# A change to a kernel

A Trainium2 kernel in raw Bass. Each change is traced through the code before it is run; then its result is given, and at the end why.

## The inputs

From the reference program:

~~~python
D_MODEL = 1024
BATCH = 1
SEQ = 256
DEPTH = 1
N_MEM = 256
SC_WIDTH = D_MODEL
SC_KERNEL = 3
CF_WIDTH = D_MODEL
CF_KERNEL = 31
XA_HEADS = 4
XA_HEAD_DIM = D_MODEL // XA_HEADS
PEER_HEADS = 8
PEER_NKEYS = 128
PEER_TOPK = 16
PEER_QDIM = 256
PEER_HALF = PEER_QDIM // 2
PEER_EXPERTS = PEER_NKEYS * PEER_NKEYS
PEER_CHUNK = 128
IN_COLS = 3 * SC_WIDTH + 2 * CF_WIDTH + 2 * D_MODEL
EPS = 1e-6
N_HEADS_A = 8
N_KV_A = 2
HEAD_DIM_A = 64
WINDOW = 128
BLOCK = 128
N_HEADS_B = 8
QK_NOPE = 64
QK_ROPE = 32
V_DIM_B = 64
Q_LORA = 256
KV_LORA = 128
ROPE_THETA = 10000.0
D_FF = 4 * D_MODEL
WIDTH_A = N_HEADS_A * HEAD_DIM_A
WIDTH_B = N_HEADS_B * V_DIM_B
KV_WIDTH_A = N_KV_A * HEAD_DIM_A
Q_HEAD_B = QK_NOPE + QK_ROPE
KV_HEAD_B = QK_NOPE + V_DIM_B
SPLITS = (D_MODEL, D_MODEL, WIDTH_A, KV_WIDTH_A, KV_WIDTH_A, Q_LORA, KV_LORA, QK_ROPE)
D_IN = int(sum(SPLITS))
SPLIT_IDX = tuple(int(i) for i in np.cumsum(SPLITS)[:-1])
_drawn_inputs = setup_inputs
def setup_inputs(seed=0):
    out = dict(first_inputs(seed))
    for name, value in second_inputs(seed + 1).items():
        if name != "x":
            out[name + "_2"] = value
    return out
def setup_inputs(seed=0):
    import zlib
    import numpy as np
    out = dict(_drawn_inputs(seed))
    spreads = {}
    factors = {'cf_b_pw1': 2.769,
     'cf_ln_g': 2.745,
     'cf_ln_b': 2.704,
     'norm_xa_g': 5.932,
     'norm_mem_g': 4.809,
     'q_a_norm_2': 7.439,
     'kv_a_norm_2': 4.657,
     'post_norm_mix_2': 3.743,
     'pre_norm_mlp_2': 12.825,
     'post_norm_mlp_2': 16.539,
     'sinks_2': 5.993}
    for name, (base, spread) in spreads.items():
        noise = np.random.default_rng([zlib.crc32(name.encode()), seed]).standard_normal(out[name].shape)
        drawn = base * np.exp(spread * noise) if base else spread * noise
        out[name] = __import__('jax').numpy.asarray(drawn.astype(out[name].dtype))
    for name, factor in factors.items():
        out[name] = (out[name] * factor).astype(out[name].dtype)
    return out
~~~

## The kernel

This version passes the check below. Parts that the changes do not touch are left out, as marked.

~~~python
from contextlib import ExitStack
import concourse.bass as bass
from concourse import mybir
F32, F32R, BF16 = mybir.dt.float32, mybir.dt.float32r, mybir.dt.bfloat16
I32, U32 = mybir.dt.int32, mybir.dt.uint32
ALU = mybir.AluOpType
ACT = mybir.ActivationFunctionType
AX = mybir.AxisListType.X
P = 128
SEQ = 256
D = 1024
DT = D // P
NC = SEQ // P
EPS = 1e-6
SCK, CFK = 3, 31
XH, XHD = 4, 256
PH, NKEYS, TOPK = 8, 128, 16
HA, HDA, KVA = 8, 64, 2
HB, NOPE, ROPE = 8, 64, 32
QHB, KVHB = NOPE + ROPE, 128
# ... lines 21 to 39 left out
VEC_AT, NVEC = {}, 0
# ... lines 41 to 44 left out
CONST_AT, NCONST = {}, 0
# ... lines 46 to 48 left out
def plan():
    p = []
    def add(weight, blocks, name, per, engine, first=0):
        for n, b in enumerate(blocks):
            p.append((weight, b, [(name, first + n * per + j) for j in range(per)], engine))
    def other(name, n, engine, first=0):
        p.append((None, 0, [(name, first + i) for i in range(n)], engine))
# ... lines 56 to 70 left out
    other("xpv", XH, "dve")
    add("w_xo", range(4), "xo", 2, "dve")
    for pair in range(PAIRS):
        add("w_peer_q", [2 * pair, 2 * pair + 1], "pq", 2, "act", 4 * pair)
        other("score", NC, "act", NC * pair)
        if pair == 0:
            other("htok", 4, "act")
    other("yt", 4, "dve")
    p.append(("w_in_2", 10, [("ka", 0), ("va", 0), ("va", 1)], "act"))
    add("w_in_2", [11], "cq", 2, "act")
    p.append(("w_in_2_tail", 0, [("ckv", 0), ("kr", 0)], "act"))
    add("w_in_2", [8, 9], "qa", 2, "act")
# ... lines 83 to 92 stand in the diff
    add("w_o_b_2", range(2), "ob", 4, "dve")
    add("w_out_2", range(4), "wo", 2, "act")
    for half in range(2):
# ... lines 96 to 98 left out
PLAN = plan()
LOADS = [(weight, b) for weight, b, _, _ in PLAN if weight]
LOAD_AT = {key: i for i, key in enumerate(LOADS)}
TILES = [(name, i, engine) for _, _, tiles, engine in PLAN for name, i in tiles]
TILE_AT = {(name, i): t for t, (name, i, _) in enumerate(TILES)}
LAST_TILE = [TILE_AT[tiles[-1]] for weight, _, tiles, _ in PLAN if weight]
LOAD_OF = {tile: LOAD_AT[weight, b] for weight, b, tiles, _ in PLAN if weight for tile in tiles}
FREE_ORDER = []
_seen = {"act": 0, "dve": 0}
for _, _, _e in TILES:
    _seen[_e] += 1
# ... lines 110 to 121 stand in the diff
         ("mix2", 8), ("kv_a", 1), ("q_a", 2), ("post_mix", 8), ("mlp", 8), ("post_mlp", 8)]
SQUARES = [(name, k) for name, k in NORMS if name != "ln_mean"]
ROOTS = [name for name, _ in NORMS if name != "ln_mean"]
NORM_AT = {name: i for i, (name, _) in enumerate(NORMS)}
NORMED = {}
_n = 0
for _name, _k in NORMS:
    if _name not in ("ln_mean", "xa", "mlp"):
        _n += _k
        NORMED[_name] = _n
SPLITS = {"h1": (8, 0, 0, None), "mem": (8, 1, 0, None), "sc": (8, 0, 0, ("gcf", 7)), "pw": (8, 1, 0, ("v", 7)),
          "merge": (8, 0, 0, ("sc", 7)), "xa": (8, 1, 0, ("pw", 7)), "o": (8, 0, 0, ("mix", 7)),
          "peer": (8, 1, 0, ("q", 7)), "h2": (8, 0, 0, ("xo", 7)), "kv": (1, 1, 0, ("pq", 15)),
          "q": (2, 1, 1, ("pq", 15)), "oa": (4, 1, 0, ("qb", 7)), "ob": (4, 1, 4, ("qb", 7)),
# ... lines 136 to 139 left out
for _name, (_k, _, _, _) in SPLITS.items():
# ... lines 141 to 144 left out
    return sum(n for _, n in SQUARES[:ROOTS.index(name)]) + k + 1
def split_count(name, k):
    return SPLIT_ENDS[name] - SPLITS[name][0] + k + 1
UNITS = [("x", h) for h in range(XH)] + [("a", h) for h in range(HA)] + [("b", h) for h in range(HB)]
PV_TILES = {"x": "xpv", "a": "apv", "b": "bpv"}
PHASES = [range(0, XH), range(XH, len(UNITS))]
U2 = NC * SEQ
def two_blocks(nc, T):
    ctx = ExitStack()
    with ctx:
        def sem(name):
            return ctx.enter_context(nc.semaphore(name))
        def sb(name, words, dt=F32):
            return ctx.enter_context(nc.sbuf_tensor(name, [P, words], dt))
        W = DT * SEQ
        CFW, CXW = CFK - 1 + SEQ, SCK - 1 + SEQ
# ... lines 161 to 163 left out
        x_hi = [sb("x_hi_a", W, F32R), sb("x_hi_b", W, F32R)]
        x_lo = [sb("x_lo_a", W, F32R), sb("x_lo_b", W, F32R)]
        vec = sb("vec", NVEC)
        const = sb("const", NCONST)
        subkeys = sb("subkeys", 2 * NKEYS)
        x_res = sb("x_res", W)
        h_norm = sb("h_norm", W)
# ... lines 171 to 218 left out
        (gate_a, gate_b, q_a, k_a, v_a, c_q, c_kv, k_r, q_b, k_b, v_b, o_a) = shared(
            ("gate_a", W, F32), ("gate_b", W, F32), ("q_a", 4 * SEQ, F32), ("k_a", KVA * SEQ, F32),
            ("v_a", NC * P, F32), ("c_q", 2 * SEQ, F32), ("c_kv", SEQ, F32), ("k_r", SEQ, F32),
            ("q_b", HB * SEQ, F32), ("k_b", HB * SEQ, F32), ("v_b", NC * D, F32), ("o_a", 4 * SEQ, F32))
# ... lines 223 to 229 left out
        STAT, SCORE, TRANS = psum[4], psum[5:7], (psum[7], psum[4])
        Y_ACC = psum[5:7]
        def v(name, i=0, n=1):
            at = VEC_AT[name] + i
            return vec[:, at:at + n]
# ... lines 235 to 239 left out
        def ct(buf, i, width=SEQ):
            return buf[:, i * width:(i + 1) * width]
# ... lines 242 to 246 left out
        x_hi_ready = sem("x_hi_ready")
        x_lo_ready = sem("x_lo_ready")
        relu_ready = sem("relu_ready")
        hid_ready = sem("hid_ready")
        vec_landed = sem("vec_landed")
        const_landed = sem("const_landed")
# ... lines 253 to 256 left out
        out_stored = sem("out_stored")
        filled = sem("filled")
        acc_ready = sem("acc_ready")
        acc_freed = {"act": sem("acc_freed_by_act"), "dve": sem("acc_freed_by_dve")}
        squared = sem("squared")
        stat_ready = sem("stat_ready")
# ... lines 263 to 269 stand in the diff
        rope_arg = sem("rope_arg")
        rope_ready = sem("rope_ready")
        cf_ready = sem("cf_ready")
        merged = sem("merged")
        residual_added = sem("residual_added")
# ... lines 275 to 302 left out
        def done(ins, s, n=1):
            ins.then_inc(s, n)
            key = id(s)
            counts[key] = counts.get(key, 0) + n
            return s, counts[key]
        def wait_drained(eng, name, i):
            engine, n = FREE_ORDER[TILE_AT[name, i]]
            eng.wait_ge(acc_freed[engine], n)
        def wait_tile(eng, name, i):
            eng.wait_ge(acc_ready, TILE_AT[name, i] + 1)
# ... lines 313 to 315 left out
        def w_lo_split(eng, api, i):
            eng.wait_ge(w_hi_ready, i + 1)
            if i >= RING:
                eng.wait_ge(acc_ready, LAST_TILE[i - RING] + 1)
            api.tensor_tensor(ring(w_lo, i), ring(raw, i), ring(w_hi, i).bitcast(F32),
                              ALU.subtract).then_inc(w_lo_ready[LO_BY[i][0]], 1)
        block = ctx.enter_context(nc.Block())
        @block.sync
        def _(sp):
            sp.dma_start(x_res[:].rearrange("p (t s) -> p t s", t=DT),
                         T["x_t"].rearrange("(t p) s -> p t s", p=P)).then_inc(x_landed, 16)
            def load(i):
                name, b = LOADS[i]
                if i >= RING:
# ... lines 330 to 337 stand in the diff
                         T["mem_t"].rearrange("(t p) s -> p t s", p=P)).then_inc(mem_landed, 16)
            sp.dma_start(pos_i, T["positions_2"].to_broadcast([P, SEQ])).then_inc(pos_landed, 16)
            sp.dma_start(pos_ci[:], T["positions_col"]).then_inc(pos_landed, 16)
# ... lines 341 to 350 stand in the diff
            g.memset(mean_d[:], 1.0 / D).then_inc(filled, 1)
            g.memset(mean_q[:], 1.0 / 256).then_inc(filled, 1)
            g.memset(mean_kv[:], 1.0 / 128).then_inc(filled, 1)
            g.memset(zeros[:], 0.0).then_inc(filled, 1)
            g.memset(cf_in[:].rearrange("p (t s) -> p t s", t=DT)[:, :, 0:CFK - 1], 0.0).then_inc(filled, 1)
            g.memset(cx_in[:].rearrange("p (t s) -> p t s", t=DT)[:, :, 0:SCK - 1], 0.0).then_inc(filled, 1)
            g.memset(eps[:], EPS).then_inc(filled, 1)
            n_lo = [0]
            def subtract_to(last):
                while n_lo[0] <= min(last, len(LOADS) - 1):
# ... lines 361 to 363 left out
            subtract_to(BEFORE_GATHERS)
            def gathers(step, stage_at, u_head, v_head):
# ... lines 366 to 369 left out
                pool.wait_ge(staged, step * 2 + (u_head is not None) if v_head is not None else 1)
# ... lines 371 to 396 left out
            for u in range(XH, XH + HA):
                _, h = UNITS[u]
# ... lines 399 to 401 left out
                g.tensor_scalar(ct(alibi, u % 2, U2), dist[:], -float(2.0 ** (-(h + 1.0) * 8.0 / HA)), None,
                                ALU.mult).then_inc(alibi_scaled, 1)
# ... lines 404 to 407 left out
        def _(pe):
            tile = [0]
            def open_tile(name, i):
                t = tile[0]
                assert TILE_AT[name, i] == t, (name, i, t)
                if t >= 4:
                    engine, n = FREE_ORDER[t - 4]
                    pe.wait_ge(acc_freed[engine], n)
                tile[0] += 1
                return ACC[t % 4]
# ... lines 418 to 422 left out
            def halves(x, k, cols=slice(0, SEQ)):
                _, pair, first, _ = SPLITS[x]
                pe.wait_ge(x_lo_ready, split_count(x, k))
# ... lines 426 to 431 left out
            def linear(name, which, wname, b, x, kt, cols, lo=0, rows=P, first_k=0, after=None):
                w = slot(wname, b)
                for j, i in enumerate(which):
# ... lines 435 to 439 left out
                    mm.then_inc(acc_ready, 1)
# ... lines 441 to 466 left out
            def attention(units, beside=lambda i: None):
                units = list(units)
                for i in range(len(units) + 3):
# ... lines 470 to 500 left out
                    if i >= 3:
# ... lines 502 to 505 left out
                        out = open_tile(PV_TILES[kind], h)
                        if kind == "x":
                            parts = [(ct(out, d), v_mem, D, h * XHD + d * P, P) for d in range(2)]
                        elif kind == "a":
                            r = slice(HDA * (h % 2), HDA * (h % 2) + HDA)
                            parts = [(out[r, 0:SEQ], v_a, P, (h // 4) * HDA, HDA)]
                        else:
                            r = slice(NOPE * (h % 2), NOPE * (h % 2) + NOPE)
                            parts = [(out[r, 0:SEQ], v_b, D, h * KVHB + NOPE, NOPE)]
                        for dst, values, row, at, width in parts:
                            for m in range(2):
                                mm = nc.tensor.matmul(dst, values[:, m * row + at:m * row + at + width], ct(pt, m),
                                                      start=(m == 0), stop=(m == 1))
# ... lines 519 to 525 stand in the diff
                linear("a", range(2 * b, 2 * b + 2), "w_in", 12 + b, "h1", DT, 256)
                if b == 1:
                    stat_sq("mem")
            for b in range(4):
                for name, first in (("c", 4), ("x", 8), ("b", 0)):
                    linear(name, range(2 * b, 2 * b + 2), "w_in", first + b, "h1", DT, 256)
            for name, first in (("gsc", 20), ("gcf", 24)):
                for b in range(4):
                    linear(name, range(2 * b, 2 * b + 2), "w_in", first + b, "h1", DT, 256)
            layer("k", "w_kv", "mem")
            for b in range(4):
                w = slot("w_kv", 4 + b)
                for c in range(NC):
                    out = open_tile("v", NC * b + c)
                    for k in range(DT):
                        mm = three(out[:, 0:256], halves("mem", k, slice(c * P, (c + 1) * P)),
                                   [half[:, k * 256:(k + 1) * 256] for half in w], k == 0, k == DT - 1)
                    mm.then_inc(acc_ready, 1)
            stat("ln_mean", lambda k: pe.wait_ge(cf_ready, k + 1), cf_acc)
            for b in range(4):
                linear("sc", range(2 * b, 2 * b + 2), "sc_w_out", b, "sc", DT, 256)
                if b == 1:
                    stat_sq("ln_var")
            layer("pw", "cf_w_pw2", "pw")
# ... lines 550 to 555 stand in the diff
                for b in (2 * pair, 2 * pair + 1):
                    linear("pq", range(2 * b, 2 * b + 2), "w_peer_q", b, "peer", DT, 256)
                if pair == 0:
                    pe.wait_ge(subkeys_landed, 16)
                wait_drained(pe, "pq", 4 * pair + 3)
                for c in range(NC):
                    out = open_tile("score", NC * pair + c)
                    for j in range(4):
                        mm = nc.tensor.matmul(out[:, j * P:(j + 1) * P], ct(q_peer, 4 * pair + j)[:, c * P:(c + 1) * P],
                                              subkeys[:, (j % 2) * NKEYS:(j % 2 + 1) * NKEYS], start=True, stop=True)
                    mm.then_inc(acc_ready, 1)
                for n in range(4 if pair == 0 else 0):
                    c, half = divmod(n, 2)
                    out = open_tile("htok", n)
# ... lines 570 to 572 left out
                    mm.then_inc(acc_ready, 1)
# ... lines 574 to 589 left out
            for c in range(NC):
# ... lines 591 to 597 left out
                for half in range(2):
# ... lines 599 to 602 left out
                    mm.then_inc(acc_ready, 1)
# ... lines 604 to 607 left out
            for c in range(NC):
# ... lines 609 to 612 left out
                mm.then_inc(acc_ready, 1)
# ... lines 614 to 621 left out
            for h in range(HB):
                out = open_tile("kn", h)
                three(out[0:NOPE, 0:SEQ], [half[:, h * KVHB:h * KVHB + NOPE] for half in w], halves("kv", 0),
                      True, True).then_inc(acc_ready, 1)
            for c in range(NC):
                for part in range(2):
                    out = open_tile("vb", 2 * c + part)
                    three(out[:, :], halves("kv", 0, slice(c * P, (c + 1) * P)),
                          [half[:, part * 512:(part + 1) * 512] for half in w], True, True).then_inc(acc_ready, 1)
            rot = k_of("rot")[NOPE:QHB, 0:QHB]
            wait_drained(pe, "kr", 0)
            out = open_tile("krot", 0)
            nc.tensor.matmul(out[0:QHB, 0:SEQ], rot, k_r[NOPE:QHB, :], start=True, stop=True).then_inc(acc_ready, 1)
            w = slot("w_q_b_2", 0)
            for h in range(HB):
                out = open_tile("qb", h)
                for k in range(2):
# ... lines 639 to 655 stand in the diff
            layer("wo", "w_out_2", "wo", after=stat_after("post_mix"))
            for half in range(2):
                for b in range(8):
                    if (half, b) == (0, 1):
                        stat_sq("mlp")
                    linear("up", range(FH * half + 2 * b, FH * half + 2 * b + 2), "w_up_2", 8 * half + b, "mlp", DT, 256)
# ... lines 662 to 666 left out
        def _(act):
            s = nc.scalar
            def square(name, ready, src):
                for k in range(dict(NORMS)[name]):
                    square_tile(name, k, ready, src)
            def square_tile(name, k, ready, src):
                if k == 0 and ROOTS.index(name):
# ... lines 674 to 685 stand in the diff
            n_hi = [0]
            def ahead(name, i):
                if (name, i) in LOAD_OF:
                    round_to(LOAD_OF[name, i] + LEAD)
            def round_to(last):
                while n_hi[0] <= min(last, len(LOADS) - 1):
                    i = n_hi[0]
                    act.wait_ge(raw_landed[i % RING], 16 * (i // RING + 1))
                    if i >= RING:
                        act.wait_ge(acc_ready, LAST_TILE[i - RING] + 1)
                    s.activation(ring(w_hi, i), ring(raw, i), ACT.Copy).then_inc(w_hi_ready, 1)
                    n_hi[0] += 1
            def normed_tile(norm_name):
                first = NORMED[norm_name] - dict(NORMS)[norm_name]
                return lambda k: act.wait_ge(normed, first + k + 1)
            def drained_tile(name, of=lambda k: k):
                return lambda k: wait_drained(act, name, of(k))
            def root(name):
                act.wait_ge(stat_ready, NORM_AT[name] + 1)
                n = ROOTS.index(name)
                if n:
                    if ROOTS[n - 1] in SCALED:
                        wait_drained(act, {"xa": "q", "mlp": "up"}[ROOTS[n - 1]], 0)
# ... lines 709 to 711 left out
            def drain(name, i, out, func=ACT.Copy, width=SEQ, bias=None, rows=slice(0, P)):
# ... lines 713 to 716 left out
            def softmax(units, beside=lambda i: None):
                units = list(units)
                for i in range(len(units) + 1):
                    if i < len(units):
                        u = units[i]
                        kind, h = UNITS[u]
                        act.wait_ge(s_front, u + 1)
                        if kind == "x" and u >= 2:
                            act.wait_ge(pt_ready, u - 1)
                        for c in range(NC):
                            at = NC * (u % 2) + c
                            p_c = ct(probs, at)
                            if kind == "x":
                                src, scale = ct(SCORE[u % 2], c), XHD ** -0.5
                            else:
                                src, scale = p_c, 1.0
                            s.activation(p_c, src, ACT.Exp, bias=neg_max[:, at:at + 1], scale=scale,
                                         accum_out=row_sum[:, at:at + 1]).then_inc(s_exp, 1)
                            if kind == "a":
                                s.activation(sink_e[:, at:at + 1], v("sinks_2", h), ACT.Exp,
                                             bias=neg_max[:, at:at + 1]).then_inc(s_sink, 1)
                    beside(i)
                    if i >= 1:
                        u = units[i - 1]
                        act.wait_ge(pt_ready, u + 1)
                        if u >= 2 and u - 2 >= units[0]:
                            kind2, h2 = UNITS[u - 2]
                            wait_tile(act, PV_TILES[kind2], h2)
                        s.activation(ct(probs_t, u % 2, U2), TRANS[u % 2][:, :], ACT.Copy).then_inc(pt_copied, 1)
# ... lines 746 to 764 left out
            s.activation(sin_t[NOPE:QHB, :], sin_t[NOPE:QHB, :], ACT.Sin).then_inc(rope_ready, 1)
            s.activation(cos_t[NOPE:QHB, :], cos_t[NOPE:QHB, :], ACT.Sin).then_inc(rope_ready, 1)
# ... lines 767 to 775 left out
            split_all("sc", drained_tile("b"), c_buf)
# ... lines 777 to 782 left out
            for b in range(2):
                ahead("sc", 2 * b)
            root("ln_var")
            for i in range(8):
                normed_tile("ln_var")(i)
                s.activation(ct(cf_acc, i), ct(sig, i), ACT.Sigmoid, bias=v("cf_ln_b", i)).then_inc(ln_sig, 1)
# ... lines 789 to 803 stand in the diff
            softmax(PHASES[0])
            split_all("o", drained_tile("xpv", lambda k: k // 2), o_x)
            for i in range(8):
                ahead("xo", i)
                square_tile("peer", i, drained_tile("xo"), x_res)
            root("peer")
            split_all("peer", normed_tile("peer"), h_norm)
            for pair in range(PAIRS):
                for i in range(4 * pair, 4 * pair + 4):
                    drain("pq", i, ct(q_peer, i))
                for c in range(NC):
                    drain("score", NC * pair + c, ct(scores, c * PAIRS + pair, 512), width=512)
                for i in range(4 if pair == 0 else 0):
# ... lines 817 to 821 left out
            def head(g_):
# ... lines 823 to 825 left out
                for k in range(TOPK):
                    act.wait_ge(v_free, g_ * TOPK + (k + 1))
                    s.activation(ct(diag, k % GR, P), ident, ACT.Copy, scale=weight[:, k:k + 1]).then_inc(diag_ready, 1)
# ... lines 829 to 837 left out
            square("final", drained_tile("yt", lambda k: 2 + k // 4), x_res)
# ... lines 839 to 844 left out
            for kv in range(KVA):
                for half in range(2):
                    ins = s.activation(ct(k_a, kv)[half * HDA:(half + 1) * HDA, :],
                                       acc("ka", 0)[kv * HDA:(kv + 1) * HDA, :], ACT.Copy)
                    if kv == KVA - 1 and half == 1:
                        ins.then_inc(acc_freed["act"], 1)
# ... lines 851 to 856 left out
            s.activation(k_r[NOPE:QHB, :], acc("kr", 0)[0:ROPE, :], ACT.Copy).then_inc(acc_freed["act"], 1)
            square("kv_a", drained_tile("ckv"), c_kv)
            for i in range(2):
                drain("qa", i, ct(q_a, i))
# ... lines 861 to 863 left out
            for i in range(2, 4):
                drain("qa", i, ct(q_a, i))
            root("q_a")
            split_all("q", normed_tile("q_a"), c_q)
            for h in range(HB):
                ahead("kn", h)
                wait_tile(act, "kn", h)
                s.activation(ct(k_b, h)[0:NOPE, :], acc("kn", h)[0:NOPE, :], ACT.Copy).then_inc(acc_freed["act"], 1)
# ... lines 872 to 874 left out
            for h in range(HB):
                ahead("qb", h)
                wait_tile(act, "qb", h)
                s.activation(ct(q_b, h)[0:QHB, :], acc("qb", h)[0:QHB, :], ACT.Copy).then_inc(acc_freed["act"], 1)
            wait_drained(act, "krot", 0)
            for h in range(HB):
                s.activation(ct(k_b, h)[NOPE:QHB, :], k_r[NOPE:QHB, :], ACT.Copy).then_inc(rope_ready, 1)
            def gate_tiles(i):
                if i % 2 == 0 and i < 16:
                    for j in (i, i + 1):
                        drain(("ga", "gb")[j // 8], j % 8, ct((gate_a, gate_b)[j // 8], j % 8))
                if i == 13:
                    split_all("oa", drained_tile("apv", lambda k: 2 * k + 1), o_a)
                if i == 16:
                    ahead("oa", 0)
            softmax(PHASES[1], gate_tiles)
            split_all("ob", drained_tile("bpv", lambda k: 2 * k + 1), o_b)
            for name, gate in (("ga", gate_a), ("gb", gate_b)):
                wait_drained(act, name, DT - 1)
# ... lines 894 to 899 left out
            for i in range(8):
                ahead("ob", i)
                split_hi("wo", i, lambda k: act.wait_ge(merged, DT + k + 1), ct(gate_a, i))
            for i in range(8):
                drain("wo", i, ct(h_norm, i))
# ... lines 905 to 912 stand in the diff
                    ahead("up", FH * half + i)
                    split_hi(f"hid{half}", i, lambda k: act.wait_ge(hid_ready, FH * half + k + 1), ct(hid, i % 4))
                for i in range(8):
                    if half == 0:
                        drain("down", i, ct(h_norm, i))
                    else:
                        ahead("down", 8 + i)
                        square_tile("post_mlp", i, drained_tile("down", lambda k: 8 + k), h_norm)
            root("post_mlp")
        @block.vector
        def _(dve):
            w_ = nc.vector
            def link(ins, s=None):
                dve.wait_ge(*done(ins, dve_step if s is None else s))
# ... lines 927 to 929 left out
            def norm(name, src, gain, dst):
                rstd_of(name)
                for i in range(NORMS[NORM_AT[name]][1]):
# ... lines 933 to 945 stand in the diff
            def norm_split(name, src, gain, dst, x):
                rstd_of(name)
                k = NORMS[NORM_AT[name]][1]
                for i in range(k + 1):
                    if i < k:
                        done(w_.scalar_tensor_tensor(out=ct(dst, i), in0=ct(src, i), scalar=v(gain, i),
                                                     in1=rstd[:], op0=ALU.mult, op1=ALU.mult), normed)
                    if i:
                        split_lo(x, i - 1, ct(dst, i - 1))
            n_lo = [0]
            def ahead(name, i):
                if (name, i) in LOAD_OF:
                    subtract_to(LOAD_OF[name, i] + LEAD)
# ... lines 959 to 965 left out
            dve.wait_ge(vec_landed, 16)
# ... lines 967 to 990 left out
            for i in range(8):
# ... lines 992 to 1001 left out
                elif i == 6:
                    dve.wait_ge(const_landed, 16)
# ... lines 1004 to 1007 left out
            def conformer_taps():
                for pair in range(4):
                    last = {}
                    for k in range(CFK):
                        for i in (2 * pair, 2 * pair + 1):
                            src = ct(cf_in, i, CFW)[:, k:k + SEQ]
                            if k == 0:
                                ins = w_.tensor_scalar(ct(cf_acc, i), src, v("cf_conv_w", i * CFK),
                                                       v("cf_conv_b", i), ALU.mult, ALU.add)
                            else:
                                dve.wait_ge(*last[i])
                                ins = w_.scalar_tensor_tensor(out=ct(cf_acc, i), in0=src,
# ... lines 1020 to 1028 left out
            for b in range(4):
                for i in range(2 * b, 2 * b + 2):
# ... lines 1031 to 1033 left out
                    dve.wait_ge(*freed(w_.tensor_tensor(ct(cx_in, i, CXW)[:, SCK - 1:], acc("x", i), ct(c_buf, i), ALU.mult)))
# ... lines 1035 to 1061 left out
            def gate_short(which):
                for i in which:
                    ahead("sc", i)
                    wait_tile(dve, "sc", i)
                    wait_drained(dve, "gsc", i)
                    freed(w_.tensor_tensor(ct(gate_sc, i), acc("sc", i), ct(gate_sc, i), ALU.mult))
            gate_short(range(4))
            norm("ln_var", sig, "cf_ln_g", sig)
            for i in range(8):
                dve.wait_ge(ln_sig, i + 1)
                link(w_.scalar_tensor_tensor(out=ct(sig, i), in0=ct(sig, i), scalar=v("cf_ln_b", i),
                                             in1=ct(cf_acc, i), op0=ALU.add, op1=ALU.mult), ln_out)
# ... lines 1074 to 1080 stand in the diff
                wait_tile(dve, "pw", i)
                wait_drained(dve, "gcf", i)
                dve.wait_ge(*freed(w_.scalar_tensor_tensor(out=ct(gate_cf, i), in0=acc("pw", i), scalar=v("cf_b_pw2", i),
                                                           in1=ct(gate_cf, i), op0=ALU.add, op1=ALU.mult)))
                link(w_.tensor_tensor(ct(gate_sc, i), ct(gate_sc, i), ct(gate_cf, i), ALU.add), merged)
# ... lines 1086 to 1107 stand in the diff
                if i == 0:
                    rstd_of("xa")
                for j in (i, i + 1):
                    wait_tile(dve, "q", j)
                    freed(w_.tensor_tensor(ct(q_x, j), acc("q", j), rstd[:], ALU.mult))
            def softmax(units, beside=lambda i: None):
                units = list(units)
                for i in range(len(units) + 3):
                    if i < len(units):
                        u = units[i]
                        kind, h = UNITS[u]
                        both = slice(NC * (u % 2), NC * (u % 2) + NC)
# ... lines 1120 to 1125 left out
                        else:
                            if u >= 2:
                                dve.wait_ge(pt_ready, u - 1)
                            if kind == "a":
                                dve.wait_ge(alibi_ready, u - XH + 1)
                                scale, bias = HDA ** -0.5, ct(alibi, u % 2, U2)
                            else:
                                scale, bias = QHB ** -0.5, k_of("causal")
# ... lines 1134 to 1136 left out
                            if kind == "a":
                                link(w_.tensor_scalar(neg_max[:, both], row_max[:, both], v("sinks_2", h), -1.0,
                                                      ALU.max, ALU.mult), s_front)
                            else:
                                link(w_.tensor_scalar(neg_max[:, both], row_max[:, both], -1.0, None, ALU.mult), s_front)
                    if 1 <= i <= len(units):
                        u = units[i - 1]
                        kind, h = UNITS[u]
                        both = slice(NC * (u % 2), NC * (u % 2) + NC)
# ... lines 1146 to 1148 left out
                            dve.wait_ge(s_sink, NC * (u - XH + 1))
                            link(w_.tensor_tensor(row_all[:, both], row_sum[:, both], sink_e[:, both], ALU.add))
                            total = row_all
                        link(w_.reciprocal(row_inv[:, both], total[:, both]))
                        p_u = ct(probs, u % 2, U2).rearrange("p (c s) -> p c s", c=NC)
                        link(w_.tensor_tensor(p_u, p_u, row_inv[:, both].unsqueeze(2).to_broadcast([P, NC, SEQ]), ALU.mult), p_ready)
                    beside(i)
                    if i >= 3:
                        u = units[i - 3]
                        kind, h = UNITS[u]
                        name = PV_TILES[kind]
                        wait_tile(dve, name, h)
                        if kind == "x":
                            freed(w_.tensor_copy(ct(o_x, h, 2 * SEQ), acc(name, h, 2 * SEQ)))
                        else:
                            r = slice(64 * (h % 2), 64 * (h % 2) + 64)
                            freed(w_.tensor_copy(ct(o_a if kind == "a" else o_b, h // 2)[r, :], acc(name, h)[r, :]))
            softmax(PHASES[0])
            wait_drained(dve, "xpv", XH - 1)
            split_all("o", o_x)
            residual("xo")
            norm_split("peer", x_res, "norm_peer_g", h_norm, "peer")
            def top16(rows, step):
# ... lines 1172 to 1177 left out
                for call in calls:
                    for n, row in enumerate(rows):
                        if last[n] is not None:
# ... lines 1181 to 1184 left out
            FINISH_LINKS = 3
            choose_links = []
            def chain(before):
                made = [0]
                def step(ins, wait=True):
                    ins.then_inc(top_step, 1)
# ... lines 1191 to 1196 left out
            def choose(p):
# ... lines 1198 to 1227 left out
                w_.tensor_tensor(gp, fv, fv[:, :, 0:1].to_broadcast([P, 2, TOPK]), ALU.subtract).then_inc(gates_in, 1)
# ... lines 1229 to 1231 left out
            def finish(p):
                step, _ = chain(p * (choose_links[0] + FINISH_LINKS) + choose_links[0])
# ... lines 1234 to 1238 left out
                step(w_.tensor_tensor(gp, gp, gsum[:, 2:4].unsqueeze(2).to_broadcast([P, 2, TOPK]), ALU.mult))
                yield
            def choose_next(p):
                yield from finish(p)
                yield from choose(p + 1)
            ahead("pq", 0)
# ... lines 1245 to 1257 stand in the diff
                for k in range(TOPK):
                    sl = k % GR
                    dve.wait_ge(u_landed[sl], g_ * (16 * TOPK // GR) + 16 * (k // GR + 1))
                    row = rows_u[:, sl * D:(sl + 1) * D]
                    w_.scalar_tensor_tensor(out=row, in0=row, scalar=1.0, in1=h_tok[:, c * D:(c + 1) * D],
                                            op0=ALU.mult, op1=ALU.mult, accum_out=pre[:, k:k + 1]).then_inc(u_free, 1)
                    if sl == GR - 1:
                        next(pieces, None)
                for _ in pieces if last else ():
                    pass
                dve.wait_ge(gelu_done, g_ + 2)
                dve.wait_ge(diag_ready, g_ * TOPK + 1)
                w_.tensor_tensor(weight[:], gel[:], gates[:, bass.ds(g_ * TOPK, TOPK)], ALU.mult).then_inc(weight_ready, 1)
# ... lines 1271 to 1281 left out
            def pair(p, c):
# ... lines 1283 to 1285 left out
            with dve.Fori(0, PAIRS) as p:
                pair(p, 0)
# ... lines 1288 to 1291 left out
            with dve.Fori(PAIRS + 1, NC * PAIRS - 1) as p:
                pair(p, 1)
# ... lines 1294 to 1299 stand in the diff
            ahead("ka", 0)
            ahead("cq", 0)
            ahead("ckv", 0)
            norm_split("kv_a", c_kv, "kv_a_norm_2", c_kv, "kv")
            ahead("qa", 0)
            norm_split("q_a", c_q, "q_a_norm_2", c_q, "q")
            ahead("qa", 2)
            ahead("kn", 0)
            def rotate(name, i, raw_rows):
                wait_tile(dve, name, i)
                link(w_.tensor_tensor(turns[r, :], acc(name, i)[r, :], sin_t[r, :], ALU.mult))
                link(w_.tensor_tensor(raw_rows, raw_rows, cos_t[r, :], ALU.mult))
                dve.wait_ge(*freed(w_.tensor_tensor(raw_rows, raw_rows, turns[r, :], ALU.add)))
# ... lines 1313 to 1321 stand in the diff
                    wait_drained(dve, "apv", HA - 1)
# ... lines 1323 to 1329 stand in the diff
                ahead("oa", i)
                wait_tile(dve, "oa", i)
                dve.wait_ge(gates_open, 1 + i // 4)
                freed(w_.tensor_tensor(ct(gate_a, i), acc("oa", i), ct(gate_a, i), ALU.mult))
            wait_drained(dve, "oa", 7)
            for i in range(8):
# ... lines 1336 to 1338 left out
                dve.wait_ge(*freed(w_.tensor_tensor(ct(gate_b, i), acc("ob", i), ct(gate_b, i), ALU.mult)))
                link(w_.tensor_tensor(ct(gate_a, i), ct(gate_a, i), ct(gate_b, i), ALU.add), merged)
                if i:
                    split_lo("wo", i - 1, ct(gate_a, i - 1))
            split_lo("wo", 7, ct(gate_a, 7))
            for i in range(0, 8, 2):
                ahead("wo", i)
# ... lines 1346 to 1367 stand in the diff
                for i in range(FH):
                    ahead("up", FH * half + i)
                    if half == 0 and i == 0:
                        rstd_of("mlp")
                    wait_tile(dve, "up", FH * half + i)
                    if i >= 4:
                        dve.wait_ge(x_lo_ready, split_count(x, i - 4))
                    elif half:
                        dve.wait_ge(x_lo_ready, split_count("hid0", FH - 1))
                    dve.wait_ge(*freed(w_.scalar_tensor_tensor(out=turns[:], in0=acc("up", FH * half + i), scalar=0.0,
                                                               in1=rstd[:], op0=ALU.max, op1=ALU.mult)))
                    link(w_.tensor_tensor(ct(hid, i % 4), turns[:], turns[:], ALU.mult), hid_ready)
# ... lines 1380 to 1396 left out
def shape_constants():
# ... lines 1398 to 1404 left out
    half = ROPE // 2
# ... lines 1406 to 1410 left out
    out[NOPE:QHB, CONST_AT["freq"]] = np.tile(freqs, 2)
    out[:, CONST_AT["iota"]:][:, :TOPK] = np.arange(TOPK)
    return out
def kernel(**inputs):
# ... lines 1415 to 1446 left out
    T = {name: nc.dram_tensor(name + "_dram", x.shape, mybir.dt.from_np(x.dtype), kind="ExternalInput").ap()
         for name, x in arrays.items()}
    T["out_t"] = nc.dram_tensor("out_dram", (D, SEQ), F32, kind="ExternalOutput").ap()
# ... lines 1450 to 1452 left out
~~~

## The check

Each version is built for the chip and then run in the instruction-level simulator with its race detector on. The run must end, and the outputs must be finite and agree with the reference within bounds. A version can fail by a data race, a semaphore race, a deadlock, NaN or inf, wrong values, a read of memory that it has not written, or a refusal by the build. The simulator fills memory that was never written with NaN and refuses most reads of bytes that still belong to an earlier tile.

## Change 1, to the kernel above

~~~diff
--- before.py
+++ after.py
@@ -83,10 +83,11 @@
     p.append(("w_kv_b_2", 0, [("kn", i) for i in range(HB)] + [("vb", i) for i in range(4)], "act"))
     other("krot", 1, "dve")
     p.append(("w_q_b_2", 0, [("qb", i) for i in range(HB)], "act"))
-    other("qrot", HB, "dve")
     for i in range(HA + HB + 3):
         if i >= 3:
             other(("apv", "bpv")[(i - 3) // HA], 1, "dve", (i - 3) % HA)
+        if i < HB:
+            other("qrot", 1, "dve", i)
         if i % 2 == 0 and i < 16:
             add("w_in_2", [i // 2], ("ga", "gb")[i // 8], 2, "act", i % 8)
     add("w_o_a_2", range(2), "oa", 4, "dve")
@@ -110,12 +111,13 @@
     FREE_ORDER.append((_e, _seen[_e]))
 BEFORE_GATHERS = LOAD_OF["pq", 15] + LEAD
 BEFORE_ATTENTION = LOAD_OF["ga", 0] + LEAD - 1
-BESIDE_TAPS = [("w_in", b) for b in (*range(12), *range(20, 28))]
-LATE_QUERIES = range(LOAD_OF["pq", 4], BEFORE_GATHERS + 1)
+DVE_BUSY = ([("w_in", b) for b in (*range(12), *range(20, 28))]
+            + [("w_peer_q", b) for b in range(2, 6)])
+LATE_QUERIES = range(LOAD_OF["pq", 12], BEFORE_GATHERS + 1)
 LO_BY = []
 _seen = {"dve": 0, "pool": 0}
 for _i in range(len(LOADS)):
-    _e = "pool" if _i % 3 == 2 and _i not in LATE_QUERIES or LOADS[_i] in BESIDE_TAPS and _i % 3 else "dve"
+    _e = "pool" if _i % 3 == 2 and _i not in LATE_QUERIES or LOADS[_i] in DVE_BUSY else "dve"
     _seen[_e] += 1
     LO_BY.append((_e, _seen[_e]))
 NORMS = [("mix", 8), ("mem", 8), ("ln_mean", 8), ("ln_var", 8), ("xa", 8), ("peer", 8), ("final", 8),
@@ -263,7 +265,6 @@
         rooted = sem("rooted")
         mean_used = sem("mean_used")
         normed = sem("normed")
-        scaled = sem("scaled")
         ln_sig = sem("ln_sig")
         ln_out = sem("ln_out")
         dve_step = sem("dve_step")
@@ -330,8 +331,8 @@
                     engine, n = LO_BY[i - RING]
                     sp.wait_ge(w_lo_ready[engine], n)
                 sp.dma_start(ring(raw, i), T[name][b]).then_inc(raw_landed[i % RING], 16)
+            sp.dma_start(vec[:], T["vecs"]).then_inc(vec_landed, 16)
             load(0)
-            sp.dma_start(vec[:], T["vecs"]).then_inc(vec_landed, 16)
             load(1)
             sp.dma_start(const[:], T["consts"]).then_inc(const_landed, 16)
             sp.dma_start(mem_raw.rearrange("p (t s) -> p t s", t=DT),
@@ -341,10 +342,12 @@
             sp.dma_start(subkeys[:].rearrange("p (a n) -> p a n", a=2), T["subkeys_t"].rearrange("a c n -> c a n")).then_inc(subkeys_landed, 16)
             for i in range(2, len(LOADS)):
                 load(i)
-            sp.wait_ge(residual_added, 2 * DT)
-            sp.dma_start(T["out_t"].rearrange("(t p) s -> p t s", p=P),
-                         x_res[:].rearrange("p (t s) -> p t s", t=DT)).then_inc(out_stored, 16)
-            sp.wait_ge(out_stored, 16)
+            for half in range(2):
+                tiles = slice(half * DT // 2, (half + 1) * DT // 2)
+                sp.wait_ge(residual_added, DT + tiles.stop)
+                sp.dma_start(T["out_t"].rearrange("(t p) s -> p t s", p=P)[:, tiles],
+                             x_res[:].rearrange("p (t s) -> p t s", t=DT)[:, tiles]).then_inc(out_stored, 16)
+            sp.wait_ge(out_stored, 32)
         @block.gpsimd
         def _(pool):
             g = nc.gpsimd
@@ -519,7 +522,6 @@
                         mm.then_inc(acc_ready, 1)
                     beside(i)
             pe.wait_ge(filled, 6)
-            pe.wait_ge(const_landed, 16)
             stat_sq("mix")
             for b in range(4):
                 linear("g", range(2 * b, 2 * b + 2), "w_in", 16 + b, "h1", DT, 256)
@@ -550,6 +552,7 @@
             layer("mix", "w_mix_out", "merge", after=stat_after("xa"))
             layer("q", "w_q", "xa")
             wait_drained(pe, "q", 7)
+            pe.wait_ge(const_landed, 16)
             attention(PHASES[0])
             layer("xo", "w_xo", "o", after=stat_after("peer"))
             for pair in range(PAIRS):
@@ -639,17 +642,19 @@
                     at = k * HB * QHB + h * QHB
                     mm = three(out[0:QHB, 0:SEQ], [half[:, at:at + QHB] for half in w], halves("q", k), k == 0, k == 1)
                 mm.then_inc(acc_ready, 1)
-            for h in range(HB):
-                out = open_tile("qrot", h)
-                wait_drained(pe, "qb", h)
-                nc.tensor.matmul(out[0:QHB, 0:SEQ], rot, ct(q_b, h)[NOPE:QHB, :],
-                                 start=True, stop=True).then_inc(acc_ready, 1)
-            def gate_tiles(i):
+            def beside_attention(i):
+                if i < HB:
+                    out = open_tile("qrot", i)
+                    wait_drained(pe, "qb", i)
+                    nc.tensor.matmul(out[0:QHB, 0:SEQ], rot, ct(q_b, i)[NOPE:QHB, :],
+                                     start=True, stop=True).then_inc(acc_ready, 1)
+                if i == HA - 1:
+                    wait_drained(pe, "qrot", HB - 1)
+                    pe.wait_ge(rope_ready, 2 + HB)
                 if i % 2 == 0 and i < 16:
                     linear(("ga", "gb")[i // 8], range(i % 8, i % 8 + 2), "w_in_2", i // 2, "h2", DT, 256)
-            wait_drained(pe, "qrot", 7)
-            pe.wait_ge(rope_ready, 2 + HB)
-            attention(PHASES[1], gate_tiles)
+            wait_drained(pe, "qa", 3)
+            attention(PHASES[1], beside_attention)
             for name, wname in (("oa", "w_o_a_2"), ("ob", "w_o_b_2")):
                 for b in range(2):
                     linear(name, range(4 * b, 4 * b + 4), wname, b, name, 4, 512)
@@ -674,12 +679,12 @@
                     act.wait_ge(stat_ready, NORM_AT[ROOTS[ROOTS.index(name) - 1]] + 1)
                 ready(k)
                 s.activation(ct(squares, k), ct(src, k), ACT.Square).then_inc(squared, 1)
-            def split_hi(x, k, ready, src):
+            def split_hi(x, k, ready, src, **scale):
                 _, pair, first, reader = SPLITS[x]
                 if reader is not None and k == 0:
                     act.wait_ge(acc_ready, TILE_AT[reader] + 1)
                 ready(k)
-                s.activation(ct(x_hi[pair], first + k), src, ACT.Copy).then_inc(x_hi_ready, 1)
+                s.activation(ct(x_hi[pair], first + k), src, ACT.Copy, **scale).then_inc(x_hi_ready, 1)
             def split_all(x, ready, src, at=0):
                 for k in range(SPLITS[x][0]):
                     split_hi(x, k, ready, ct(src, at + k))
@@ -789,15 +794,16 @@
                 if i % 2:
                     split_hi("pw", i - 1, lambda k: act.wait_ge(ln_out, k + 1), ct(sig, i - 1))
                     split_hi("pw", i, lambda k: act.wait_ge(ln_out, k + 1), ct(sig, i))
-            for b in range(2, 4):
-                ahead("sc", 2 * b)
+                if i == 3:
+                    ahead("sc", 4)
+            ahead("sc", 6)
             for i in range(8):
                 ahead("pw", i)
                 split_hi("merge", i, lambda k: act.wait_ge(merged, k + 1), ct(gate_sc, i))
             for i in range(8):
                 ahead("mix", i)
                 square_tile("xa", i, drained_tile("mix"), x_res)
-                split_hi("xa", i, lambda k: act.wait_ge(scaled, k + 1), ct(h_norm, i))
+                split_hi("xa", i, lambda k: None, ct(x_res, i), scale=v("norm_xa_g", i))
             root("xa")
             for i in range(8):
                 ahead("q", i)
@@ -905,8 +911,9 @@
                 square_tile("post_mix", i, drained_tile("wo"), h_norm)
             root("post_mix")
             for i in range(DT):
-                split_hi("mlp", i, lambda k: act.wait_ge(scaled, DT + k + 1), ct(h_norm, i))
-                square_tile("mlp", i, lambda k: act.wait_ge(residual_added, k + 1), x_res)
+                split_hi("mlp", i, lambda k: act.wait_ge(residual_added, k + 1), ct(x_res, i),
+                         scale=v("pre_norm_mlp_2", i))
+                square_tile("mlp", i, lambda k: None, x_res)
             root("mlp")
             for half in range(2):
                 for i in range(FH):
@@ -933,13 +940,18 @@
                     tok = done(w_.scalar_tensor_tensor(out=ct(dst, i), in0=ct(src, i), scalar=v(gain, i),
                                                        in1=rstd[:], op0=ALU.mult, op1=ALU.mult), normed)
                 dve.wait_ge(*tok)
-            def split_lo(x, k, src):
+            def split_lo(x, k, src, gain=None):
                 _, pair, first, reader = SPLITS[x]
                 if reader is not None and k == 0:
                     dve.wait_ge(acc_ready, TILE_AT[reader] + 1)
                 dve.wait_ge(x_hi_ready, split_count(x, k))
-                w_.tensor_tensor(ct(x_lo[pair], first + k), src, ct(x_hi[pair], first + k).bitcast(F32),
-                                 ALU.subtract).then_inc(x_lo_ready, 1)
+                out, hi = ct(x_lo[pair], first + k), ct(x_hi[pair], first + k).bitcast(F32)
+                if gain is None:
+                    ins = w_.tensor_tensor(out, src, hi, ALU.subtract)
+                else:
+                    ins = w_.scalar_tensor_tensor(out=out, in0=src, scalar=v(gain, k), in1=hi,
+                                                  op0=ALU.mult, op1=ALU.subtract)
+                ins.then_inc(x_lo_ready, 1)
             def split_all(x, src):
                 for k in range(SPLITS[x][0]):
                     split_lo(x, k, ct(src, k))
@@ -1074,7 +1086,9 @@
                 if i % 2:
                     split_lo("pw", i - 1, ct(sig, i - 1))
                     split_lo("pw", i, ct(sig, i))
-            gate_short(range(4, 8))
+                if i == 3:
+                    gate_short(range(4, 6))
+            gate_short(range(6, 8))
             wait_drained(dve, "sc", 7)
             for i in range(8):
                 ahead("pw", i)
@@ -1086,22 +1100,16 @@
                 if i:
                     split_lo("merge", i - 1, ct(gate_sc, i - 1))
             split_lo("merge", 7, ct(gate_sc, 7))
-            def scale(gain, i):
-                return done(w_.tensor_scalar(ct(h_norm, i), ct(x_res, i), v(gain, i), None, ALU.mult), scaled)
             def residual(name, scaled_for=None):
                 for i in range(8):
                     ahead(name, i)
                     wait_tile(dve, name, i)
                     token = freed(w_.tensor_tensor(ct(x_res, i), acc(name, i), ct(x_res, i), ALU.add))
-                    if scaled_for is not None:
-                        x, gain = scaled_for
-                        if i:
-                            split_lo(x, i - 1, ct(h_norm, i - 1))
-                        dve.wait_ge(*token)
-                        scale(gain, i)
+                    if scaled_for is not None and i:
+                        split_lo(scaled_for[0], i - 1, ct(x_res, i - 1), scaled_for[1])
+                dve.wait_ge(*token)
                 if scaled_for is not None:
-                    split_lo(x, 7, ct(h_norm, 7))
-                wait_drained(dve, name, 7)
+                    split_lo(scaled_for[0], 7, ct(x_res, 7), scaled_for[1])
             residual("mix", ("xa", "norm_xa_g"))
             for i in range(0, 8, 2):
                 ahead("q", i)
@@ -1245,13 +1253,13 @@
             ahead("pq", 2)
             wait_drained(dve, "score", 0)
             chosen = choose(0)
-            for i in range(4, 16, 2):
+            for i in range(4, 12, 2):
                 next(chosen)
                 ahead("pq", i)
+            for _ in chosen:
+                pass
             wait_drained(dve, "htok", 3)
             wait_drained(dve, "score", NC * PAIRS - 1)
-            for _ in chosen:
-                pass
             def products(g_, c, pieces=(), last=False):
                 pieces = iter(pieces)
                 dve.wait_ge(gelu_done, g_ + 1)
@@ -1294,6 +1302,8 @@
             pieces = finish(NC * PAIRS - 1)
             products(NC * PH - 2, 1, pieces)
             products(NC * PH - 1, 1)
+            for i in (12, 14):
+                ahead("pq", i)
             take_y(1)
             norm("final", x_res, "final_norm_g", x_res)
             norm_split("mix2", x_res, "pre_norm_mix_2", h_norm, "h2")
@@ -1313,9 +1323,9 @@
             dve.wait_ge(rope_ready, 2)
             rotate("krot", 0, k_r[r, :])
             ahead("qb", 0)
-            for h in range(HB):
-                rotate("qrot", h, ct(q_b, h)[r, :])
-            def gate_loads(i):
+            def beside_attention(i):
+                if i < HB:
+                    rotate("qrot", i, ct(q_b, i)[r, :])
                 if i % 2 == 0 and i < 16:
                     ahead(("ga", "gb")[i // 8], i % 8)
                 if i == 13:
@@ -1323,7 +1333,7 @@
                     split_all("oa", o_a)
                 if i == 17:
                     ahead("oa", 0)
-            softmax(PHASES[1], gate_loads)
+            softmax(PHASES[1], beside_attention)
             wait_drained(dve, "bpv", HB - 1)
             split_all("ob", o_b)
             for i in range(8):
@@ -1346,22 +1356,19 @@
             def post_norm(name, gain, scaled_for=None):
                 rstd_of(name)
                 for i in range(DT + 1):
-                    if scaled_for is not None and i >= 3:
-                        split_lo(scaled_for[0], i - 3, ct(h_norm, i - 3))
                     if i < DT:
                         tok = done(w_.scalar_tensor_tensor(out=ct(h_norm, i), in0=ct(h_norm, i), scalar=v(gain, i),
                                                            in1=rstd[:], op0=ALU.mult, op1=ALU.mult), normed)
+                    if i >= 2 and scaled_for is not None:
+                        split_lo(scaled_for[0], i - 2, ct(x_res, i - 2), scaled_for[1])
                     if i:
                         dve.wait_ge(*last)
                         added = done(w_.tensor_tensor(ct(x_res, i - 1), ct(x_res, i - 1), ct(h_norm, i - 1), ALU.add),
                                      residual_added)
-                    if scaled_for is not None and i >= 1:
-                        dve.wait_ge(*added)
-                        scale(scaled_for[1], i - 1)
                     last = tok
-                for i in range(DT - 2, DT) if scaled_for is not None else ():
-                    split_lo(scaled_for[0], i, ct(h_norm, i))
                 dve.wait_ge(*added)
+                if scaled_for is not None:
+                    split_lo(scaled_for[0], DT - 1, ct(x_res, DT - 1), scaled_for[1])
             post_norm("post_mix", "post_norm_mix_2", ("mlp", "pre_norm_mlp_2"))
             for half in range(2):
                 x = f"hid{half}"
~~~

### Trace

1. Hunks in order:
   - PLAN: `qrot` tiles go one per attention step, after the PV tile and before the gate tiles.
   - `LO_BY`: all of `DVE_BUSY` goes to the pool engine; `LATE_QUERIES` starts at pq 12.
   - Semaphore `scaled` is removed.
   - The vec DMA is issued first.
   - The output is stored in two halves (`out_stored` 32).
   - PE's `const_landed` wait moves to before `attention(PHASES[0])`.
   - PE: `beside_attention` issues `qrot` in the loop, with the `rope_ready` wait at i = 7.
   - ACT: `split_hi` takes a scale and reads `x_res` for xa and mlp; `ahead("sc", 4)` moves to i = 3.
   - DVE: `split_lo` takes a gain; `gate_short(4..5)` moves into the loop; `residual` and `post_norm` drop `scale`; `ahead("pq", 12/14)` moves after the products; `rotate("qrot", i)` moves into `softmax`'s beside.

2. Output halves. `tiles.stop` is 4, then 8, so the waits are 12 and 16. `post_norm("post_mix")` gives 8 increments and post_mlp gives 8 more, in DVE order. Tiles 0–3 are final at 12, and later adds touch tiles 4–7. The Trainium skill's DMA page warns that two DMAs sharing a semaphore make intermediate values meaningless; the only wait is the full 32, which both must reach. Closed.

3. Constants and vec. PE's printed early work uses `mean_d` and weights; the printed const user (`rot`) comes after the new wait. DVE still has `dve.wait_ge(vec_landed, 16)`. ACT reads `v("cf_ln_b", i)` before `norm_xa_g`, after `normed` increments from DVE, which follow that wait. The bytes have landed.

4. xa path. Does ACT read `x_res` tile i too early? `square_tile("xa", i, drained_tile("mix"), x_res)` waits for the DVE increment attached to the add that wrote tile i, and `split_hi` follows it on the ACT queue. DVE reads tile i-1 after `dve.wait_ge(x_hi_ready, split_count(x, k))`, and ACT made that increment after waiting for the write. At i = 1 this is tile 0; at i = 7 it is tile 6; then `dve.wait_ge(*token)` precedes tile 7. The scale operand is a [P,1] column, which ACTIVATE takes as a pointer operand, and `scalar_tensor_tensor` takes one likewise. Numerically hi + lo still represents x times gain. This holds.

5. mlp path. At DVE i = 2, `split_lo` of tile 0 needs ACT's `split_hi` 0, which needs `residual_added` ≥ 1, incremented at i = 1. At i = 8 tile 6 was added at i = 7. Tile 7 comes after `dve.wait_ge(*added)`. There is no cycle, and the square's `None` wait stands behind the split's wait on the same queue.

6. Conformer part. At DVE i = 3, `gate_short(4..5)` calls `ahead("sc", 4)`, which may wait on ACT's rounding. ACT calls `ahead("sc", 4)` at its own i = 3, after needing only `ln_out` 4, already linked. Tiles 6 and 7 follow both loops. `sc` tiles are still freed in order 4, 5, 6, 7, with no other freed tile printed between. Closed.

7. Low halves. Peer blocks 2–5 go to the pool, blocks 6–7 to DVE. `ahead("pq", 10)` reaches block 5 + `LEAD`. `LEAD`'s value is left out; with 2 it reaches block 7, and the later calls cover the two following weights. The moved 12 and 14 calls fit that. With 1 it would hang, but nothing printed says 1. `for _ in chosen` drains before the waits on the last scores; `choose(0)` follows the first score drain. Nothing here is shown broken.

8. PE and PLAN order for the second attention. PE at step i opens the PV tile (i ≥ 3), then calls `beside(i)`: qrot, then the gates. This matches PLAN, so the assert in `open_tile` holds. Tile run from i = 3, with t the index of apv 0: apv0 t, qrot3 t+1, apv1 t+2, qrot4 t+3, ga4 t+4, ga5 t+5, apv2 t+6, qrot5 t+7. The b units begin at i = 8, after `wait_drained(pe, "qrot", HB - 1)` and the `rope_ready` wait at i = 7.

9. DVE's freeing order against that plan. `FREE_ORDER.append((_e, _seen[_e]))` numbers DVE frees in tile order: if apv0 is the n-th, qrot3 is n+1. Does DVE free in that order? In `softmax`, `beside(i)` stands before `if i >= 3:` with its `freed(w_.tensor_copy(...))`. At i = 3 DVE therefore runs `rotate("qrot", 3, ...)`, whose last add increments `acc_freed["dve"]` to n, and only then copies apv0, giving n+1. The two are swapped. Earlier besides freed no DVE tile, so the order of beside and drain was immaterial before.

10. Who relies on n? `open_tile` for ga4 (t+4) waits for `FREE_ORDER[t]`, count n, and returns the bank of apv0. Count n now means qrot3 has been rotated; apv0's copy may still be pending or running. PE's matmuls for ga4 may then write the bank that DVE reads. ga5 waits for n+1, which does cover the copy, but ga4 comes earlier. The next case is apv2 (t+6), which waits on apv1's number, met by qrot4's rotation. The same swap holds at i = 4 to 7.

11. Does another wait order it? To reach ga4, PE passes unit 4's scores, a transpose stage, apv1 and qrot4. Opening apv1 waits on ga2's free and qrot4 on ga3's, both by ACT. apv1 needs unit 1's probabilities, from DVE at i = 2. DVE's apv0 copy sits at the end of its i = 3. Transposing unit 2 needs only `p_ready` from i = 3's middle part, before the beside; transposing unit 3 would need i = 4, after the copy. The transpose lines (470–500) are left out; PV at i-3 in a loop of `len(units) + 3` suggests a lag of two for transposes. ga4's weights do not order it on a printed line: `ahead("ga", 2)` at i = 2 already reaches past its block for `LEAD` ≥ 1. No printed line closes the gap.

12. Is there a deadlock from the swap? PE's wait on qrot 7 needs the apv4 copy as well; PE issued apv4 before it, and DVE copies it right after its beside. It proceeds. By i = 13 the counts agree again, so `split_all("oa")` is safe.

13. Weighing. The residual, store and conformer changes close on printed waits. The `qrot` interleave gives `acc_freed["dve"]` counts that no longer name the tile they were planned for, so a gate tile can be written into an accumulator bank whose PV result is still being copied. The forecast is a data race on a PSUM bank, first at ga4 against apv0. The remaining doubt is whether the unprinted transpose lines order it.

Verdict before the run: it fails with a data race (chance of passing: 22 in 100).

### Result

The version failed with a data race.

~~~text
PsumBankConflict: PSUM bank conflict (core 0): DVE READ(bank3) and the earlier PE WRITE(bank3) both use PSUM bank 3, partitions 0-31, and nothing orders them: the earlier instruction is PE instruction #4255 and engine DVE is only synchronized with PE instructions through #4238.
Prior Instruction I-6823 :  PE Matmult out=[dt.float32@bank3_set:[[512, 128], [1, 256]]] in=[dt.float32r@x_lo_a_set+512:[[2048, 128], [1, 256]], dt.float32r@w_hi_set+2560:[[6144, 128], [1, 128]]] start_tensor_calc=False stop_tensor_calc=False tile_size=(128, 128) tile_position=(0, 0) 
Current Instruction I-14064 : DVE TensorCopy wait:S[acc_ready]>=188 out=[dt.float32@o_a_set:[[1024, 64], [1, 256]]] in=[dt.float32@bank3_set:[[512, 64], [1, 256]]]  update:S[acc_freed_by_dve]++1
~~~

## Trying a fix

Steps 9 and 10 found it: the TensorCopy into `o_a_set` is apv 0's copy, acc_ready 188; PE #4255 is the gate matmul reusing bank3, and DVE is ordered only through #4238. DVE must free PV before qrot, as planned; moving its `beside(i)` supplies that at every step.

~~~diff
--- before.py
+++ after.py
@@ -1161,5 +1161,4 @@
                         p_u = ct(probs, u % 2, U2).rearrange("p (c s) -> p c s", c=NC)
                         link(w_.tensor_tensor(p_u, p_u, row_inv[:, both].unsqueeze(2).to_broadcast([P, NC, SEQ]), ALU.mult), p_ready)
-                    beside(i)
                     if i >= 3:
                         u = units[i - 3]
@@ -1172,4 +1171,5 @@
                             r = slice(64 * (h % 2), 64 * (h % 2) + 64)
                             freed(w_.tensor_copy(ct(o_a if kind == "a" else o_b, h // 2)[r, :], acc(name, h)[r, :]))
+                    beside(i)
             softmax(PHASES[0])
             wait_drained(dve, "xpv", XH - 1)
~~~

DVE now copies apv before rotating qrot at steps 3 to 7, so each free count names its planned tile and ga 4 waits for apv 0's copy. PE also issues PV before its beside work, so the new DVE wait should close no cycle. The weight splits now stand behind the PV copy; a later wait on them, or a second fault in the last post-norm or the halved store, is the remaining risk. Chance of passing: 87 in 100.

The patched version passed the check.

The run confirms that no data race, deadlock or wrong value remains in the simulator; the patched version was not run on a chip. The patch cures the fault and keeps the whole change. It gives up some freedom: from step 3 on, DVE's rotations and low-half splits stand behind the PV copy. The other place to mend is to put `qrot` before the PV tile in both `PLAN` and PE's `attention`, which no run tested.

## Why change 1 failed

`acc_freed["dve"]` is a counter with no identity: a wait for a tile covers it only if that tile is among the frees counted by then. Freeing in PLAN order guarantees this; the numbering comes from `FREE_ORDER.append((_e, _seen[_e]))`. Previously every `qrot` was rotated before `softmax(PHASES[1], ...)`. A chip would be harmed: `ga` 4 can overwrite values not yet copied, and the Trainium skill's PSUM page says same-bank access is not arbitrated.

The trace in hindsight. Steps 8 to 10 decided it, and they hold. Their recounts hold too: t+4 waits on count n, t+5 on n+1, and t+6 on `apv` 1's number, which `qrot` 4 meets.

One clause of step 1 is false: the vec DMA is not issued first, because the `x_res` DMA still precedes it; the change moves it ahead of `load(0)`. Nothing later rests on that clause.

Step 11 rested on the left-out transpose lines; the result settles that nothing there orders the copy before the matmul. Step 7 rested on the left-out `LEAD`; the patched version keeps the moved `ahead` calls and its run ends, so the hang feared there does not occur. The same run closes step 12's deadlock question for the patched order. The trace named no second fault, and the run showed none.

To carry over. When several tiles share one counting semaphore for being freed, and a change interleaves a new kind of tile, compare the planned tile order with the order in which the freeing engine's loop actually increments, inside each trip.
